# A change to a kernel

A Trainium2 kernel in raw Bass. Each change is traced through the code before it is run; then its result is given, and at the end why.

## The inputs

From the reference program:

~~~python
D_MODEL = 1024
BATCH = 1
SEQ = 256
DEPTH = 2
GRID_W = 64
D_GROUP = 256
N_GROUPS = 4
D_MIX = N_GROUPS * D_GROUP
HEAD_DIM = 64
CONV_A_WIDTH = 31
CONV_B_WIDTH = 3
SWA_Q_HEADS = D_GROUP // HEAD_DIM
SWA_KV_HEADS = 2
SWA_WINDOW = 128
SWA_BLOCK = 128
NA_HEADS = D_GROUP // HEAD_DIM
NA_KH_MAX = 8
NA_KW = 16
ROPE_THETA = 10000.0
EPS = 1e-6
NEG_INF = -1e30
SPLIT_SIZES = (
    D_GROUP, D_GROUP, D_GROUP,
    D_GROUP, D_GROUP, D_GROUP, D_GROUP,
    SWA_Q_HEADS * HEAD_DIM, SWA_KV_HEADS * HEAD_DIM,
    SWA_KV_HEADS * HEAD_DIM, D_GROUP,
    NA_HEADS * HEAD_DIM, NA_HEADS * HEAD_DIM,
    NA_HEADS * HEAD_DIM, D_GROUP,
)
D_IN = sum(SPLIT_SIZES)
D_MIX_2 = D_MODEL
FOX_WIDTH = D_MIX_2 // 4
DIL_WIDTH = D_MIX_2 // 4
HGRN_WIDTH = D_MIX_2 // 2
FOX_HEADS = FOX_WIDTH // HEAD_DIM
DIL_HEADS = DIL_WIDTH // HEAD_DIM
HGRN_EXPAND = 128
HGRN_HEADS = HGRN_WIDTH // HGRN_EXPAND
HGRN_VDIM = HGRN_WIDTH // HGRN_HEADS
HGRN_FDIM = HGRN_HEADS * HGRN_EXPAND
def setup_inputs(seed=0):
    out = dict(first_inputs(seed))
    for name, value in second_inputs(seed + 1).items():
        if name != "x":
            out[name + "_2"] = value
    return out
def setup_inputs(seed=0):
    import zlib
    import numpy as np
    out = dict(_drawn_inputs(seed))
    spreads = {}
    factors = {'conv_a_b': 4.641,
     'ln_a_g': 3.039,
     'ln_a_b': 8.0,
     'swa_sink': 8.0,
     'na_rpb': 5.955,
     'ffn1_norm_2': 4.644,
     'mix_norm_2': 4.104,
     'hgrn_lower_bounds_2': 31.968,
     'hgrn_out_norm_2': 22.678,
     'ffn2_norm_2': 5.581,
     'final_norm_2': 8.283}
    for name, (base, spread) in spreads.items():
        noise = np.random.default_rng([zlib.crc32(name.encode()), seed]).standard_normal(out[name].shape)
        drawn = base * np.exp(spread * noise) if base else spread * noise
        out[name] = jnp.asarray(drawn.astype(out[name].dtype))
    for name, factor in factors.items():
        out[name] = (out[name] * factor).astype(out[name].dtype)
    return out
~~~

## The kernel

This version passes the check below. Parts that the changes do not touch are left out, as marked.

~~~python
from contextlib import ExitStack
import numpy as np
import concourse.bass as bass
from concourse import mybir
F32 = mybir.dt.float32
F32R = mybir.dt.float32r
I32 = mybir.dt.int32
ACT = mybir.ActivationFunctionType
ALU = mybir.AluOpType
P = 128
TOKENS = 256
D = 1024
# ... lines 13 to 22 left out
PHASES = (("b1", 0), ("b1", 1), ("f1", 0), ("mix", 0), ("f2", 0), ("f1", 1), ("mix", 1), ("f2", 1))
# ... lines 24 to 58 left out
    mult = ((d >= 0) & (d <= 128)).astype(np.int64) + ((d >= 0) & (d % 4 == 0)) + ((d >= 0) & (d % 16 == 0))
# ... lines 60 to 91 left out
START = tuple(sum(TILES[p] for p, _ in PHASES[:n]) for n in range(len(PHASES) + 1))
# ... lines 93 to 95 left out
FUSED = PHASES.index(("f1", 0))
END = len(PHASES)
# ... lines 98 to 101 left out
FEEDS = [n for n, (kind, _) in enumerate(PHASES) if kind in ("f1", "f2")]
NORM = {n: n for n in range(END)}
NORM[END] = 11
MISC = {
    "b1": ("sum", "gate", "cq", "ck", "dq", "dk", "sC0a", "sC0b", "sD0a", "sD0b", "tC00", "tC01", "vC0", "sC1a", "sC1b",
# ... lines 107 to 115 stand in the diff
    def use(n, name, bank):
        plan[n, name] = bank, count[bank]
        count[bank] += 1
    for n, (kind, _) in enumerate(PHASES):
        for c in range(7 if kind in ("b1", "mix") else NFF):
# ... lines 121 to 146 left out
def program(nc, x_in, w_in, par_in, cst_in, lev_in, msk_in, pos_in, rpb_in, lng_in, lnb_in, out):
    ctx = ExitStack()
    def sb(name, shape, dt=F32, where=None):
        return (where or ctx).enter_context(nc.sbuf_tensor("s_" + name, shape, dt))
    def sem(name):
        return ctx.enter_context(nc.semaphore(name))
# ... lines 153 to 185 left out
    arena = ExitStack()
    hh = sb("hh", [P, NFT, TOKENS], F32R, arena)
    hl = sb("hl", [P, NFT, TOKENS], F32R, arena)
    gu = sb("gu", [P, 2, 2, TOKENS], F32, arena)
    sg = sb("sg", [P, 2, TOKENS], F32, arena)
# ... lines 191 to 199 stand in the diff
    ha = sb("ha", [P, 2, 256], F32, arena)
    hp = sb("hp", [P, 2, 286], F32, arena)
    acc = sb("acc", [P, 2, 256], F32, arena)
    an = sb("an", [P, 2, 256], F32, arena)
# ... lines 204 to 219 left out
    bacc = sb("bacc", [P, 2, 256], F32, arena)
    bz = sb("bz", [P, 2, 256], F32, arena)
    cdz = sb("cdz", [P, 2, 512], F32, arena)
    bst = sb("bst", [P, 2, 6], F32, arena)
# ... lines 224 to 230 stand in the diff
    y2r = [sb(f"y2r{j}", [P, 4, TOKENS], F32R, arena) for j in range(2)]
    fd = sb("fd", [P, 4, TOKENS], F32, arena)
    span = sb("span", [P, 4 * TOKENS], F32, arena)
    fg = sb("fg", [P, 2, 512], F32, arena)
# ... lines 235 to 240 left out
    ax = sb("ax", [P, 4, P], F32, arena)
    dj = sb("dj", [P, P], mybir.dt.bfloat16, arena)
    dia = sb("dia", [P, 2, 4], F32, arena)
    hs = sb("hs", [P, 2, 4], F32, arena)
    fqk = sb("fqk", [P, 2, 2, 4, 66], F32, arena)
    vv = sb("vv", [P, 2, 512], F32, arena)
    fqt = sb("fqt", [P, 4, TOKENS], F32, arena)
# ... lines 248 to 256 stand in the diff
    qd, kd = qkt[:, 0, :, :], qkt[:, 1, :, :]
    dlqk = fqk[:, :, :, :, :].rearrange("p t a h d -> p t (a h d)")[:, :, 0:512]
    ident = cst[:, CST["ident"]:CST["ident"] + P]
    sums_at = (ssum[:, :], rbc[:, 1, :])
# ... lines 261 to 266 left out
    def gain_of(n, k):
        if n == FUSED:
            return gfg[:, k:k + 1]
        return pcol("gain", 8 * GAIN[PHASES[n]] + k)
    plan = bank_plan()
    ld_gain, ld_par, ld_cst, ld_first = sem("ld_gain"), sem("ld_par"), sem("ld_cst"), sem("ld_first")
    ld_x = [sem(f"ld_x{q}") for q in range(4)]
    ld_w = [sem(f"ld_w{i}") for i in range(NR)]
    ld_ln, ld_nab, ld_lev, ld_late, st_out = sem("ld_ln"), sem("ld_nab"), sem("ld_lev"), sem("ld_late"), sem("st_out")
    main_done = sem("main_done")
    filled = {b: sem(f"filled{b}") for b in range(4, 8)}
    emptied = [sem(f"emptied{b}") for b in range(8)]
    high_done, low_done = sem("high_done"), sem("low_done")
    xh_done, xl_done, xs_done = sem("xh_done"), sem("xl_done"), sem("xs_done")
    sq_done, pair_done, sum_done, last_sq = sem("sq_done"), sem("pair_done"), sem("sum_done"), sem("last_sq")
    last_x, last_kept = sem("last_x"), sem("last_kept")
    ms_done, rms_step, rs_done, gfg_done = sem("ms_done"), sem("rms_step"), sem("rs_done"), sem("gfg_done")
    junk_done, gained = sem("junk_done"), sem("gained")
    sg_done, hb_done, hh_done, hl_done = sem("sg_done"), sem("hb_done"), sem("hh_done"), sem("hl_done")
    pads_done, nab_done, sig_done, conv_done = sem("pads_done"), sem("nab_done"), sem("sig_done"), sem("conv_done")
    bn_done, lnr_done, affine_done, act_a_done = sem("bn_done"), sem("lnr_done"), sem("affine_done"), sem("act_a_done")
    ya_done, cv_done, dv_done, rope_done = sem("ya_done"), sem("cv_done"), sem("dv_done"), sem("rope_done")
    yh_done, gate_c_done, gate_d_done = sem("yh_done"), sem("gate_c_done"), sem("gate_d_done")
    bcx_done, bconv_done, bsilu_done, yb_done = sem("bcx_done"), sem("bconv_done"), sem("bsilu_done"), sem("yb_done")
# ... lines 291 to 296 stand in the diff
    am_zero, ones_done = sem("am_zero"), sem("ones_done")
    fzt_done, fz_step, fz_act, cum_done = sem("fzt_done"), sem("fz_step"), sem("fz_act"), sem("cum_done")
    fsig_done, kk_done, dia_done = sem("fsig_done"), sem("kk_done"), sem("dia_done")
    span_done, level_ready, am_done = sem("span_done"), sem("level_ready"), sem("am_done")
    last_done = [sem(f"last_done{q}") for q in range(4)]
    rot_done, turned_done = sem("rot_done"), sem("turned_done")
    hsq_done, hrms_step, hgate_done, y2h_done = sem("hsq_done"), sem("hrms_step"), sem("hgate_done"), sem("y2h_done")
# ... lines 304 to 307 left out
    def out_done(n, q):
        return half(START[n] + (88 + 11 * q + 10 if PHASES[n][0] in ("f1", "f2") else 56 + 8 + 2 * q + 1), 1)
    def bank(n, name):
        return plan[n, name][0]
    def psum(n, name):
        return pb[plan[n, name][0]]
    def full(n, name):
        b, before = plan[n, name]
        return filled[b], before + 1
    def fill(n, name):
        return filled[plan[n, name][0]], 1
    def gone(n, name):
        b, before = plan[n, name]
        return emptied[b], before + 1
    def empty(n, name):
        return emptied[plan[n, name][0]], 1
# ... lines 324 to 333 left out
    def yh_count(n, name):
        kind, l = PHASES[n]
        return (4 * l + ("yC", "yD", "yA", "yB").index(name) if kind == "b1" else 8 + 2 * l + ("yF", "yL").index(name)) + 1
# ... lines 337 to 340 left out
    def flat(ap):
        return ap.rearrange("p a b -> p (a b)")
    def at_of(a):
        return at1 if a in "CD" else at2
    def keys_of(a, t):
        return TOKENS if a in "CD" else P * (t + 1)
    def score_place(n, a, t, h):
# ... lines 348 to 353 stand in the diff
    def pe_program(pe):
        at = [0]
        def claim(n, name):
            b, before = plan[n, name]
            if before:
                pe.wait_ge(emptied[b], before)
            return pb[b]
        def project_tokens(n, tile, c, k):
# ... lines 362 to 368 left out
            for t in range(2):
                ts = slice(P * t, P * (t + 1))
                o = (claim(n, ("in", c, t)) if k == 0 else psum(n, ("in", c, t)))[:, :]
# ... lines 372 to 417 left out
        def out_of_mixers(n, tile, i):
# ... lines 419 to 421 left out
            if q == 0:
# ... lines 423 to 426 left out
                else:
                    pe.wait_ge(*gone(n, {0: "yF", 2: "yL", 4: "g0", 6: "g1"}[ks[0]]))
# ... lines 429 to 437 left out
        def tiles(n, upto):
            kind = PHASES[n][0]
            while at[0] < START[n] + upto:
                tile = at[0]
                i = tile - START[n]
                if kind in ("b1", "mix"):
                    if i < 56:
                        project_tokens(n, tile, i // 8, i % 8)
                    else:
                        out_of_mixers(n, tile, i - 56)
                elif i < 88:
                    project_features(n, tile, i // 8, i % 8)
                else:
                    out_of_feed(n, tile, i - 88)
                at[0] += 1
# ... lines 453 to 456 left out
        def norm_sums(n, kinds):
# ... lines 458 to 462 left out
            for kind in range(kinds):
                for t in range(2):
                    c = 4 * kind + 2 * t
                    r = pe.matmul(o[:, c:c + 2], sums_at[kind][:, P * t:P * (t + 1)], ones, start=c == 0, stop=n != END,
                                  skip_group_check=True)
            if n != END:
                r.then_inc(*fill(n, "sum"))
        def spread(n, name, row, ready):
            pe.wait_ge(rms_step, ready)
            o = claim(n, name)
            for t in range(2):
                turn(o[:, P * t:P * (t + 1)], rs[:, row, t:t + 1].to_broadcast([P, P]), fill(n, name) if t else None)
        def score(n, a, t, q_of, k_of):
            nk = keys_of(a, t)
            for h in range(4):
                if h < 2:
                    claim(n, f"s{a}{t}" + "ab"[h])
                r = pe.matmul(score_place(n, a, t, h), q_of(h), k_of(h)[:, 0:nk], start=True, stop=True)
                if h > 1:
                    r.then_inc(*fill(n, f"s{a}{t}" + "ab"[h % 2]))
# ... lines 483 to 489 stand in the diff
                for h in range(4):
                    turn(o[:, P * h:P * (h + 1)], s[:, h, P * kt:P * (kt + 1)], fill(n, name) if h == 3 else None)
        def weigh(n, a, t, value):
            kts = keys_of(a, t) // P
            for kt in range(kts):
                pe.wait_ge(*gone(n, f"t{a}{t}{kt}"))
            o = claim(n, f"v{a}{t}")
            for h in range(4):
                for kt in range(kts):
# ... lines 499 to 504 stand in the diff
                for t in range(2):
                    turn(o[:, TOKENS * p + P * t:TOKENS * p + P * (t + 1)], src(t, p),
                         fill(n, name) if p == count - 1 and t else None)
        def mixers1(n):
            l = PHASES[n][1]
            pairs = lambda h: slice(64 * (h % 2), 64 * (h % 2) + 64)
            def score_c(t):
                score(n, "C", t, lambda h: cqt[pairs(h), h // 2, P * t:P * (t + 1)], lambda h: ckt[pairs(h), :])
            def score_d(t):
                score(n, "D", t, lambda h: dqt[pairs(h), h // 2, P * t:P * (t + 1)], lambda h: dkt[pairs(h), h // 2, :])
            value_c = lambda kt, h: cv[:, kt, 64 * (h % 2):64 * (h % 2) + 64]
            value_d = lambda kt, h: dv[:, kt, 64 * h:64 * h + 64]
# ... lines 517 to 520 left out
            turn_block(n, "gate", lambda t, p: ha[:, t, P * p:P * (p + 1)])
# ... lines 522 to 585 left out
        def mixers2(n):
# ... lines 587 to 589 left out
            def level(i):
                m = 1 << i
                pe.wait_ge(level_ready, 8 * l + i + 1)
                o = claim(n, f"m{i}")
                for h in range(4):
                    if m == P:
                        r = pe.matmul(o[:, hd(h)], kd[:, h, 0:P], qd[:, h, P:TOKENS], start=True, stop=True)
                        continue
                    for t in range(2):
                        keys, queries = kd[:, h, P * t:P * (t + 1)], qd[:, h, P * t:P * (t + 1)]
                        at = 2 * h + t
                        if m == 64:
                            r = pe.matmul(o[0:64, 64 * at:64 * (at + 1)], keys[:, 0:64], queries[:, 64:P], start=True, stop=True)
                        elif m == 32:
                            for k in (0, 64):
                                r = pe.matmul(o[k:k + 32, 32 * at:32 * (at + 1)], keys[:, k:k + 32], queries[:, k + 32:k + 64],
                                              start=True, stop=True)
                        else:
                            r = pe.matmul(o[:, 64 * at:64 * (at + 1)], keys, level_view(queries, m)[:, :, 1, :], start=True,
                                          stop=True)
                r.then_inc(*fill(n, f"m{i}"))
            value = lambda o: lambda kt, h: vv[:, kt, o + 64 * h:o + 64 * h + 64]
            def score_fox(t):
                score(n, "F", t, lambda h: fqt[0:66, h, P * t:P * (t + 1)], lambda h: fkt[0:66, h, :])
# ... lines 614 to 629 left out
            r.then_inc(*fill(n, "ff"))
# ... lines 631 to 644 left out
            pe.matmul(o[:, 4:8], tri, fz[:, 3, 1, :], start=False, stop=True).then_inc(*fill(n, "cum"))
            tiles(n, 12)
            pe.wait_ge(fsig_done, 2 * l + 2)
            for j in range(2):
                turn_block(n, f"f{j}", lambda t, p: fg[:, t, hd(2 * j + p)])
            for h in range(4):
# ... lines 651 to 654 left out
                turn_block(n, f"qk{h}", lambda t, p: (qq, kk)[p][:, t, hd(h)])
            tiles(n, 26)
            pe.wait_ge(*gone(n, ("in", 2, 1)))
            pe.wait_ge(*gone(n, "cum"))
            pe.wait_ge(ones_done, 2 * l + 2)
            for j in range(2):
                for p in range(2):
                    name = "f" + "qk"[j] + str(p)
                    o = claim(n, name)
                    for h in range(2):
# ... lines 665 to 719 stand in the diff
            for t in range(2):
                o = claim(n, f"o{t}")
                for h in range(4):
                    if t == 1:
                        pe.matmul(o[:, hd(h)], ax[:, h, :], hv[:, 0, hd(h)], start=True, stop=False)
                    r = pe.matmul(o[:, hd(h)], am[:, h, t, :], hv[:, t, hd(h)], start=t == 0, stop=True)
                r.then_inc(*fill(n, f"o{t}"))
            tiles(n, 63)
            pe.wait_ge(hgate_done, 8 * (l + 1))
            for j in range(2):
                turn_block(n, f"g{j}", lambda t, p: ho[:, t, P * (2 * j + p):P * (2 * j + p + 1)])
# ... lines 731 to 734 left out
        for n, (kind, _) in enumerate(PHASES):
# ... lines 736 to 743 left out
        for c in range(2 * TOKENS // P):
            if c % 2 == 0:
                pe.wait_ge(last_sq, c // 2 + 1)
            r = pe.matmul(o[:, 2 * (c % 2):2 * (c % 2) + 2], sq[:, 1, P * c:P * (c + 1)], ones, start=False, stop=c > 1,
                          skip_group_check=True)
        r.then_inc(*fill(END, "sum"))
        spread(END, "last", NORM[END], rms_count(END))
        spread(END, "last2", NORM[END], rms_count(END))
    def act_program(act):
        at = [0]
        def copy(o, src, scale=1.0):
            return act.activation(o, src, ACT.Copy, scale=scale)
        def split(n, upto):
            while at[0] < min(START[n] // TPU + upto, NUNITS):
                u = at[0]
                r, s, parts = u % NR, u % NS, TPU if u < SPLIT_UNITS else 1
                w = UNIT // parts
                if u >= NS:
                    act.wait_ge(main_done, 2 * TPU * (u - NS + 1))
                for c in range(parts):
                    if u == 0 and c:
                        act.wait_ge(ld_first, 16)
                    else:
                        act.wait_ge(ld_w[r], 16 * (u // NR + 1))
                    copy(wh[:, s, w * c:w * (c + 1)], wraw[:, r, w * c:w * (c + 1)]).then_inc(high_done, 1)
                at[0] += 1
        def input_high(n, q):
# ... lines 771 to 777 left out
            for k in (2 * q, 2 * q + 1):
                copy(x_block(xh, n, k), x[:, k, :], gain_of(n, k)).then_inc(xh_done, 1)
# ... lines 780 to 790 left out
        def next_input(n, at_units):
            for q in range(4):
# ... lines 793 to 796 left out
                else:
# ... lines 798 to 801 left out
                    copy(y[:, 2 * q + 1, :], x[:, 2 * q + 1, :], pcol("gl", 2 * q + 1)).then_inc(gained, 1)
            if n + 1 == END:
                act.wait_ge(*full(END, "last2"))
                copy(ssum[:, :], psum(END, "last2")[:, 0:TOKENS]).then_inc(last_kept, 1)
        def exponential(n, a, t):
            l = PHASES[n][1]
            nk, slot = keys_of(a, t), SLOT[a, t]
            st = at_of(a).stat
            for h in range(4):
                if h < 2:
                    act.wait_ge(low_s[a], low_count(l, t, h))
                else:
                    act.wait_ge(*gone(n, f"s{a}{t}" + "ab"[h % 2]))
                s = at_of(a).s[:, slot, h, 0:nk]
                act.activation(s, s, ACT.Exp, bias=st[:, slot, 0, h:h + 1], scale=-1.0,
                               accum_out=st[:, slot, 1, h:h + 1]).then_inc(exp_s[a], 1)
            if a == "C":
                act.wait_ge(sink_done, 2 * l + t + 1)
                act.activation(st[:, slot, 2, :], st[:, slot, 2, :], ACT.Exp).then_inc(exp_s[a], 1)
        def turned_weights(n, a, t, kt, before):
            name = f"t{a}{t}{kt}"
# ... lines 823 to 829 stand in the diff
        def mixers1(n):
            l = PHASES[n][1]
            r = lambda t: rs[:, NORM[n], t:t + 1]
# ... lines 833 to 837 left out
            def padded():
                act.wait_ge(*full(n, "gate"))
                copy(hp[:, :, 15:271], psum(n, "gate")[:, :].rearrange("p (c t) -> p c t", c=2)).then_inc(*empty(n, "gate"))
            def window_values():
                for t in range(2):
                    act.wait_ge(main_done, projected(n, 1, t))
                    copy(cv[:, t, :], psum(n, ("in", 1, t))[:, 384:512], r(t)).then_inc(cv_done, 1)
# ... lines 845 to 854 left out
            act.wait_ge(*full(n, "cq"))
            copy(flat(cqt[:, :, :]), psum(n, "cq")[:, :]).then_inc(*empty(n, "cq"))
            split(n, 17)
            for t in range(2):
# ... lines 859 to 861 left out
                copy(dqk[:, t, 256:512], o[:, 256:512], r(t)).then_inc(*empty(n, ("in", 2, t)))
            split(n, 18)
            act.wait_ge(*full(n, "dq"))
            copy(flat(dqt[:, :, :]), psum(n, "dq")[:, :]).then_inc(*empty(n, "dq"))
            act.wait_ge(*full(n, "dk"))
            copy(flat(dkt[:, :, :]), psum(n, "dk")[:, :]).then_inc(*empty(n, "dk"))
# ... lines 868 to 874 left out
            for t in range(2):
                act.wait_ge(main_done, projected(n, 3, t))
                copy(dv[:, t, :], psum(n, ("in", 3, t))[:, 0:256], r(t)).then_inc(dv_done, 1)
# ... lines 878 to 910 left out
            for t in range(2):
                act.wait_ge(main_done, projected(n, 5, t))
                copy(bcx[:, t, :], psum(n, ("in", 5, t))[:, 0:256], r(t)).then_inc(bcx_done, 1)
# ... lines 914 to 916 left out
            act.wait_ge(*full(n, "bx"))
            copy(bp[:, :, 1:257], psum(n, "bx")[:, :].rearrange("p (c t) -> p c t", c=2)).then_inc(*empty(n, "bx"))
# ... lines 919 to 937 left out
            copy(flat(y1[0][:, 2:4, :]), flat(bacc[:, :, :])).then_inc(yh_done, 1)
            next_input(n, (38, 39, 40, 41))
        def feed(n):
# ... lines 941 to 945 left out
            def hidden_high(c):
                for j in range(2):
                    act.wait_ge(hb_done, NFT * fi + 2 * c + j + 1)
                    copy(hh[:, 2 * c + j, :], hb[:, j, :]).then_inc(hh_done, 1)
            split(n, 10 if n == FUSED else 8)
            for name, slot in (("rbc", RBC_SLOT[n]),) + ((("gfx", 1),) if n == FUSED else ()):
                act.wait_ge(*full(n, name))
                copy(rbc[:, slot, :], psum(n, name)[:, 0:TOKENS]).then_inc(*empty(n, name))
# ... lines 954 to 965 left out
        def mixers2(n):
# ... lines 967 to 970 left out
            act.wait_ge(*full(n, "lb"))
            copy(lbb, psum(n, "lb")[:, :]).then_inc(*empty(n, "lb"))
            split(n, 6)
            act.wait_ge(*full(n, "ff"))
            copy(fzt[0:8, :], psum(n, "ff")[0:8, 0:TOKENS]).then_inc(fzt_done, 1)
            split(n, 7)
            act.wait_ge(*gone(n, "ff"))
# ... lines 978 to 994 left out
            for h in range(4):
                if h == 2:
                    split(n, 16)
                act.wait_ge(*full(n, f"qk{h}"))
                copy(qkt[:, :, h, :], psum(n, f"qk{h}")[:, :].rearrange("p (a b) -> p a b", a=2)).then_inc(*empty(n, f"qk{h}"))
            split(n, 17)
            for t in range(2):
                act.wait_ge(main_done, projected(n, 2, t))
                o = [psum(n, ("in", 2, t))[:, 256 * j:256 * (j + 1)].rearrange("p (h d) -> p h d", h=4) for j in range(2)]
                copy(fqk[:, t, 0, :, 0:64], o[0], rs8[:, NORM[n], t:t + 1])
                copy(fqk[:, t, 1, :, 0:64], o[1], r(t)).then_inc(*empty(n, ("in", 2, t)))
            split(n, 18)
# ... lines 1007 to 1022 stand in the diff
                o = psum(n, ("in", 4, t))
# ... lines 1024 to 1044 stand in the diff
                act.wait_ge(main_done, projected(n, 6, t))
                copy(hv[:, t, :], psum(n, ("in", 6, t))[:, :], r(t)).then_inc(*empty(n, ("in", 6, t)))
            y_high(n, "yL", y2, 2)
            split(n, 34)
# ... lines 1049 to 1056 left out
            for k in range(4):
                act.wait_ge(*full(n, f"g{k // 2}"))
                copy(y2r[0][:, k, :], psum(n, f"g{k // 2}")[:, TOKENS * (k % 2):TOKENS * (k % 2 + 1)],
# ... lines 1060 to 1079 left out
    def dve_program(dve):
        at = [0]
        def split(n, upto):
            while at[0] < min(START[n] // TPU + upto, NUNITS):
                u = at[0]
                r, s, parts = u % NR, u % NS, TPU if u < SPLIT_UNITS else 1
                w = UNIT // parts
                for c in range(parts):
                    dve.wait_ge(high_done, pieces(u) + c + 1)
                    part = slice(w * c, w * (c + 1))
                    dve.tensor_tensor(wl[:, s, part], wraw[:, r, part], wh[:, s, part].bitcast(F32),
                                      ALU.subtract).then_inc(low_done, 1)
                at[0] += 1
# ... lines 1093 to 1115 left out
        def mean_squares(n):
            i = NORM[n]
            sums = lambda kind: psum(n, "sum")[:, 4 * kind:4 * kind + 4].rearrange("p (t s) -> p t s", s=2)[:, :, 0]
            dve.wait_ge(*full(n, "sum"))
            if n == FUSED:
                dve.tensor_scalar(ms[:, i, :], sums(0), 1.0 / D, EPS, ALU.mult, ALU.add)
                dve.tensor_scalar(ms[:, 10, :], sums(1), 1.0 / D, None, ALU.mult).then_inc(*empty(n, "sum"))
            else:
                dve.tensor_scalar(ms[:, i, :], sums(0), 1.0 / D, EPS, ALU.mult, ALU.add).then_inc(*empty(n, "sum"))
        def scores_low(n, a, t, mask, scale, before, sink=None):
            l = PHASES[n][1]
            nk, slot, st = keys_of(a, t), SLOT[a, t], at_of(a).stat
            if before:
                dve.wait_ge(*full(n, before))
            for h in range(4):
                name = f"s{a}{t}" + "ab"[h % 2]
                if h < 2:
                    dve.wait_ge(*full(n, name))
                dve.tensor_tensor_reduce(
                    at_of(a).s[:, slot, h, 0:nk], score_place(n, a, t, h), mask(h), -scale,
# ... lines 1136 to 1142 left out
        def reciprocals(n, a, t):
            l = PHASES[n][1]
            slot, st = SLOT[a, t], at_of(a).stat
            dve.wait_ge(exp_s[a], exps(a, l, t))
            if a == "C":
# ... lines 1148 to 1153 stand in the diff
            dve.wait_ge(rec_s[a], 2 * l + t + 1)
            dve.tensor_tensor(
                o[:, t, :].rearrange("p (h d) -> p h d", h=4),
                psum(n, f"v{a}{t}")[:, 0:256].rearrange("p (h d) -> p h d", h=4),
                at_of(a).stat[:, SLOT[a, t], 3, :].unsqueeze(2).to_broadcast([P, 4, 64]), ALU.mult).then_inc(
                    *empty(n, f"v{a}{t}"))
        def y_low(n, name, parts, k):
            dve.wait_ge(yh_done, yh_count(n, name))
            dve.tensor_tensor(flat(parts[1][:, k:k + 2, :]), psum(n, name)[:, :], flat(parts[0][:, k:k + 2, :]).bitcast(F32),
                              ALU.subtract).then_inc(*empty(n, name))
        def lower_bounds_start():
            lb = [pcols("lb", 4 * j, 4) for j in range(2)]
            m, e0, e1, s = (lbt[:, j, :] for j in range(4))
            dve.wait_ge(ld_par, 16)
            dve.tensor_tensor(m, lb[0], lb[1], ALU.max).then_inc(lb_step, 1)
            dve.wait_ge(lb_step, 1)
            dve.tensor_tensor(e0, lb[0], m, ALU.subtract).then_inc(lb_step, 1)
            dve.tensor_tensor(e1, lb[1], m, ALU.subtract).then_inc(lb_step, 1)
# ... lines 1172 to 1199 left out
        def mixers1(n):
# ... lines 1201 to 1271 left out
            def layer_stats():
                o = psum(n, "conv")
                dve.wait_ge(*full(n, "conv"))
# ... lines 1275 to 1314 left out
            dve.wait_ge(*full(n, "ck"))
# ... lines 1316 to 1405 left out
            dve.wait_ge(*full(n, "bz"))
            dve.wait_ge(bconv_done, 6 * l + 6)
            dve.tensor_tensor(flat(bacc[:, :, :]), flat(bacc[:, :, :]), psum(n, "bz")[:, :], ALU.mult).then_inc(*empty(n, "bz"))
# ... lines 1409 to 1412 left out
        def feed(n):
            fi = FEEDS.index(n)
            def scaled(c):
                for j in range(2):
# ... lines 1417 to 1419 left out
                    dve.tensor_tensor(gu[:, j, :, :], psum(n, ("in", c, j))[:, :].rearrange("p (a b) -> p a b", a=2),
                                      rbc[:, RBC_SLOT[n], :].unsqueeze(1).to_broadcast([P, 2, TOKENS]), ALU.mult).then_inc(
# ... lines 1422 to 1456 left out
        def mixers2(n):
# ... lines 1458 to 1465 left out
            for t in range(2):
# ... lines 1467 to 1469 left out
                dve.scalar_tensor_tensor(fz[:, 0, t, :], o[:, 8 * t + 4:8 * t + 8], r(t), fz[:, 0, t, :], ALU.mult,
                                         ALU.add).then_inc(*(empty(n, "ff") if t else (fz_step, 1)))
            split(n, 7)
            dve.wait_ge(*gone(n, "ff"))
# ... lines 1474 to 1483 left out
            dve.wait_ge(*full(n, "cum"))
            dve.tensor_copy(fqk[:, :, 0, :, 64:65], c)
            dve.tensor_scalar(fqk[:, :, 1, :, 65:66], c, -1.0, None, ALU.mult).then_inc(*empty(n, "cum"))
            split(n, 11)
            dve.wait_ge(lb_done, 4)
            for h in range(4):
                name = f"f{h // 2}"
                dve.wait_ge(*full(n, name))
# ... lines 1492 to 1496 left out
            dve.wait_ge(*gone(n, "f0"))
            dve.wait_ge(*gone(n, "f1"))
# ... lines 1499 to 1515 left out
            dve.tensor_tensor(flat(qd), flat(qd), flat(fd[:, :, :]), ALU.mult).then_inc(level_ready, 1)
            split(n, 18)
            for p in range(2):
                dve.wait_ge(*full(n, f"fk{p}"))
                dve.tensor_copy(flat(fkt[0:66, 2 * p:2 * p + 2, :]), psum(n, f"fk{p}")[0:66, :]).then_inc(*empty(n, f"fk{p}"))
            def advance(i):
                m = 1 << i
                dve.wait_ge(*full(n, f"m{i}"))
                dve.wait_ge(level_ready, 8 * l + i + 1)
                dve.wait_ge(span_done, 6 * (l + 1))
                base = qkt[:, 0, 0, m:2 * m]
                both = bass.AP(base.tensor, base.offset, [list(base.ap[0]), [2 * m, 2 * TOKENS // m], [4 * TOKENS - m, 2], [1, m]])
                factor = fall(i).rearrange("p (b s) -> p b s", s=2).unsqueeze(3).to_broadcast([P, 2 * TOKENS // m, 2, m])
                dve.tensor_tensor(both, both, factor, ALU.mult).then_inc(level_ready, 1)
            def blocks(i):
                m = 1 << i
                name = f"m{i}"
                o = psum(n, name)
                dve.wait_ge(*full(n, name))
                if i == 0:
                    dve.wait_ge(am_zero, l + 1)
                    dve.wait_ge(ld_late, 32)
                else:
                    dve.wait_ge(*gone(n, f"m{i - 1}"))
                a = am[:, :, :, :].rearrange("p h t q -> p (h t) q")
                if m == 64:
                    dve.tensor_copy(a[0:64, :, 64:P], o[0:64, :].rearrange("p (b q) -> p b q", b=8)).then_inc(*empty(n, name))
                elif m == 32:
                    for k in (0, 64):
                        dve.tensor_copy(a[k:k + 32, :, k + 32:k + 64], o[k:k + 32, 0:256].rearrange("p (b q) -> p b q", b=8)).then_inc(
                            *(empty(n, name) if k else (am_done, 1)))
                else:
                    b = lambda ap: ap.rearrange("p a (b i) -> p a b i", i=m)
                    dve.copy_predicated(
                        a.rearrange("p a (b s i) -> p a b s i", s=2, i=m)[:, :, :, 1, :],
                        b(msk[:, 4 - i, :].unsqueeze(1).to_broadcast([P, 8, 64])),
                        b(o[:, :].rearrange("p (a q) -> p a q", a=8))).then_inc(*empty(n, name))
            def turned_weights(a, t, before):
                name = f"t{a}{t}0"
# ... lines 1555 to 1561 stand in the diff
                scores_low(n, "L", t, lambda h: cview("dil", P * (t + 1), P * (1 - t)), 1.0, f"tF{t}{t}")
            def turn_dilated(t):
                heads = dlqk[:, t, :].rearrange("p (h d) -> p h d", d=64)
                x1, x2 = heads[:, :, 0:8], heads[:, :, 8:16]
                cos = cosd[:, t:t + 1, :].to_broadcast([P, 8, 8])
                sin = sind[:, t:t + 1, :].to_broadcast([P, 8, 8])
# ... lines 1568 to 1575 left out
                dve.tensor_tensor(x2, tmp[2], tmp[3], ALU.add).then_inc(turned_done, 1)
            def head_values(t):
                dve.wait_ge(*full(n, f"o{t}"))
                for h in range(4):
# ... lines 1580 to 1635 stand in the diff
            head_values(1)
            split(n, 34)
            dve.wait_ge(hrms_step, 2 * l + 2)
            for t in range(2):
# ... lines 1640 to 1665 left out
        dve.wait_ge(*full(END, "last"))
# ... lines 1667 to 1671 left out
    def pool_program(pool):
        def add_squares(n):
            for q in range(3 if n == END else 4):
                for kind in range(kinds_of(n)):
# ... lines 1676 to 1678 left out
                    if q == 0:
                        if n:
                            pool.wait_ge(*full(n - 1, "sum"))
# ... lines 1682 to 1689 left out
        def root(n):
            i = NORM[n]
            half_power = cview("negh", 2)
            pool.wait_ge(*gone(n, "sum"))
# ... lines 1694 to 1697 left out
            if n == FUSED:
                r1, m2 = rs[:, 10, :], ms[:, 10, :]
                pool.tensor_copy(r1, rs[:, i, :]).then_inc(rms_step, 1)
                pool.wait_ge(rms_step, n + 2)
                pool.tensor_tensor(m2, m2, r1, ALU.mult).then_inc(rms_step, 1)
                pool.wait_ge(rms_step, n + 3)
                pool.tensor_tensor(m2, m2, r1, ALU.mult).then_inc(rms_step, 1)
                pool.wait_ge(rms_step, n + 4)
                pool.tensor_scalar(m2, m2, EPS, None, ALU.add).then_inc(rms_step, 1)
                pool.wait_ge(rms_step, n + 5)
                pool.tensor_tensor(m2, m2, half_power, ALU.pow).then_inc(rms_step, 1)
                pool.wait_ge(rms_step, n + 6)
                pool.tensor_tensor(rs[:, i, :], m2, r1, ALU.mult).then_inc(rms_step, 1)
# ... lines 1711 to 1714 left out
        def mixers1(n):
# ... lines 1716 to 1739 left out
            pool.tensor_tensor(an[:, :, :], an[:, :, :], ln[:, 0:1, :].to_broadcast([P, 2, 256]), ALU.mult).then_inc(affine_done, 1)
            pool.wait_ge(affine_done, 2 * l + 1)
            pool.tensor_tensor(an[:, :, :], an[:, :, :], ln[:, 1:2, :].to_broadcast([P, 2, 256]), ALU.add).then_inc(affine_done, 1)
        def rotation():
# ... lines 1744 to 1754 left out
            pool.tensor_tensor(a, freq[:, :].unsqueeze(1).to_broadcast([P, 2, 8]),
                               posf[:, :].unsqueeze(2).to_broadcast([P, 2, 8]), ALU.mult).then_inc(turn_step, 1)
# ... lines 1757 to 1791 left out
        def mixers2(n):
# ... lines 1793 to 1798 left out
            pool.wait_ge(*gone(n, "lb"))
# ... lines 1800 to 1808 left out
        pool.tensor_tensor(gfg[:, :], pcols("gf", 0, 8), pcols("gain", 8 * GAIN["f1", 0], 8), ALU.mult).then_inc(gfg_done, 1)
# ... lines 1810 to 1824 left out
        pool.tensor_tensor(yq, yq, ssum[:, :].unsqueeze(1).to_broadcast([P, 2, TOKENS]), ALU.mult).then_inc(last_done[1], 1)
    def sp_program(sp):
        def load_x(q):
            sp.dma_start(flat(x[:, 2 * q:2 * q + 2, :]), x_in[:, NCOL * q:NCOL * (q + 1)]).then_inc(ld_x[q], 16)
# ... lines 1829 to 1832 left out
        def load_bias(n):
            if n:
                sp.wait_ge(*gone(n - 1, ("out", 3)))
            sp.dma_start(nab[:, :, :, :].rearrange("p a b c -> p (a b c)"), rpb_in[PHASES[n][1]]).then_inc(ld_nab, 16)
# ... lines 1837 to 1846 left out
        for u in range(NR, NUNITS):
# ... lines 1848 to 1850 left out
            elif u == 28:
                sp.dma_start(flat(msk[:, :, :]), msk_in[:, :]).then_inc(ld_late, 16)
# ... lines 1853 to 1855 left out
        for q in (0, 2, 1, 3):
            sp.wait_ge(last_done[q], 1)
            sp.dma_start(out[:, NCOL * q:NCOL * (q + 1)], flat(y[:, 2 * q:2 * q + 2, :])).then_inc(st_out, 16)
# ... lines 1859 to 1924 left out
def pack_parameters(a):
# ... lines 1926 to 1943 left out
    ff = a["w_in_2"][:, :, B2_AT["ff"]:B2_AT["ff"] + 4]
# ... lines 1945 to 1978 left out
~~~

## The check

Each version is built for the chip and then run in the instruction-level simulator with its race detector on. The run must end, and the outputs must be finite and agree with the reference within bounds. A version can fail by a data race, a semaphore race, a deadlock, NaN or inf, wrong values, a read of memory that it has not written, or a refusal by the build. The simulator fills memory that was never written with NaN and refuses most reads of bytes that still belong to an earlier tile.

## Change 1, to the kernel above

~~~diff
--- before.py
+++ after.py
@@ -107,9 +107,9 @@
            "tD00", "tD01", "vD0", "sD1a", "sD1b", "tC10", "tC11", "vC1", "tD10", "tD11", "vD1", "yC", "yD", "conv",
            "bx", "yA", "bz"),
     "f": ("sum", "rbc"),
-    "mix": ("lb", "ff", "sum", "cum", "f0", "f1", "qk0", "qk1", "qk2", "qk3", "fq0", "fq1", "fk0", "fk1", "m0", "sF0a",
-            "sF0b", "m1", "m2", "tF00", "m3", "vF0", "sF1a", "sF1b", "m4", "tF10", "tF11", "m5", "vF1", "m6", "yF", "m7",
-            "lq", "lk", "sL0a", "sL0b", "tL00", "vL0", "sL1a", "sL1b", "tL10", "tL11", "vL1", "yL", "o0", "o1", "g0", "g1"),
+    "mix": ("lb", "ff", "sum", "cum", "f0", "f1", "qk0", "qk1", "qk2", "qk3", "fq0", "fq1", "fk0", "fk1", "sF0a", "sF0b",
+            "m0", "tF00", "sF1a", "sF1b", "m1", "tF10", "tF11", "m2", "yF", "m3", "lq", "lk", "m4", "sL0a", "sL0b", "m5",
+            "tL00", "sL1a", "sL1b", "m6", "tL10", "tL11", "m7", "yL", "o0", "o1", "g0", "g1"),
 }
 def bank_plan():
     plan, count, pair, turn = {}, [0] * 8, 0, 0
@@ -191,9 +191,9 @@
     hb = sb("hb", [P, 2, TOKENS], F32, arena)
     arena.close()
     class Attention:
-        def __init__(self, where, name):
+        def __init__(self, where, name, slots):
             self.s = sb(name + "_s", [P, 2, 4, TOKENS], F32, where)
-            self.pt = sb(name + "_pt", [P, 2, 4, P], F32, where)
+            self.pt = sb(name + "_pt", [P, slots, 4, P], F32, where)
             self.stat = sb(name + "_stat", [P, 2, 4, 4], F32, where)
     arena = ExitStack()
     y1 = [sb(f"y1{j}", [P, 8, TOKENS], F32R, arena) for j in range(2)]
@@ -224,7 +224,7 @@
     bmv = sb("bmv", [P, 2, 2], F32, arena)
     lnr = sb("lnr", [P, 2], F32, arena)
     nsk = sb("nsk", [P, 4], F32, arena)
-    at1 = Attention(arena, "at1")
+    at1 = Attention(arena, "at1", 2)
     arena.close()
     arena = ExitStack()
     y2 = [sb(f"y2{j}", [P, 4, TOKENS], F32R, arena) for j in range(2)]
@@ -248,9 +248,8 @@
     fkt = sb("fkt", [P, 4, TOKENS], F32, arena)
     fz = sb("fz", [P, 4, 2, 4], F32, arena)
     rt = kk[:, 0, :].rearrange("p (n h i) -> p n h i", n=4, i=8)
-    fo = sb("fo", [P, 2, 256], F32, arena)
-    fzt = fo[:, 0, :]
-    at2 = Attention(arena, "at2")
+    fzt = sb("fzt", [P, TOKENS], F32, arena)
+    at2 = Attention(arena, "at2", 3)
     y = at2.s[:, :, :, :].rearrange("p a h k -> p (a h) k")
     arena.close()
     lbb = qkt[:, 0, 0:2, :].rearrange("p b c -> p (b c)")
@@ -291,6 +290,7 @@
     sink_done, den_done = sem("sink_done"), sem("den_done")
     low_s = {a: sem("low_s" + a) for a in "CDFL"}
     exp_s = {a: sem("exp_s" + a) for a in "CDFL"}
+    norm_s = {a: sem("norm_s" + a) for a in "FL"}
     rec_s = {a: sem("rec_s" + a) for a in "CDFL"}
     lb_step, lb_exp, lb_done = sem("lb_step"), sem("lb_exp"), sem("lb_done")
     ffw_high, ffw_done, turn_step, turn_sin = sem("ffw_high"), sem("ffw_done"), sem("turn_step"), sem("turn_sin")
@@ -348,6 +348,8 @@
         nk = keys_of(a, t)
         return psum(n, f"s{a}{t}" + "ab"[h % 2])[:, nk * (h // 2):nk * (h // 2 + 1)]
     SLOT = {("C", 0): 0, ("D", 0): 1, ("C", 1): 0, ("D", 1): 1, ("F", 0): 0, ("F", 1): 1, ("L", 0): 0, ("L", 1): 1}
+    def turned_slot(a, t, kt):
+        return 2 if a in "FL" and t == 0 else kt
     EXP_PER = {"C": 5, "D": 4, "F": 4, "L": 4}
     def exps(a, l, t):
         return EXP_PER[a] * (2 * l + t + 1)
@@ -483,7 +485,10 @@
         def turn_weights(n, a, t):
             l = PHASES[n][1]
             s = at_of(a).s[:, SLOT[a, t], :, :]
-            pe.wait_ge(exp_s[a], exps(a, l, t) - (1 if a == "C" else 0))
+            if a in "FL":
+                pe.wait_ge(norm_s[a], 2 * l + t + 1)
+            else:
+                pe.wait_ge(exp_s[a], exps(a, l, t) - (1 if a == "C" else 0))
             for kt in range(keys_of(a, t) // P):
                 name = f"t{a}{t}{kt}"
                 o = claim(n, name)
@@ -499,6 +504,20 @@
                     r = pe.matmul(o[:, 64 * h:64 * (h + 1)], at_of(a).pt[:, kt, h, :], value(kt, h), start=kt == 0,
                                   stop=kt == kts - 1)
             r.then_inc(*fill(n, f"v{a}{t}"))
+        def weigh_turned(n, a, value):
+            for t in range(2):
+                for kt in range(t + 1):
+                    pe.wait_ge(*gone(n, f"t{a}{t}{kt}"))
+            o = claim(n, "y" + a)
+            for t in range(2):
+                for p in range(2):
+                    for kt in range(t + 1):
+                        for e in range(2):
+                            h = 2 * p + e
+                            r = pe.matmul(o[64 * e:64 * (e + 1), TOKENS * p + P * t:TOKENS * p + P * (t + 1)], value(kt, h),
+                                          at_of(a).pt[:, turned_slot(a, t, kt), h, :], start=kt == 0, stop=kt == t,
+                                          skip_group_check=True)
+            r.then_inc(*fill(n, "y" + a))
         def turn_block(n, name, src, count=2):
             o = claim(n, name)
             for p in range(count):
@@ -665,55 +684,41 @@
                         for t in range(2):
                             turn(o[0:66, TOKENS * h + P * t:TOKENS * h + P * (t + 1)], fqk[:, t, j, 2 * p + h, :],
                                  fill(n, name) if h and t else None)
-            tiles(n, 27)
-            level(0)
             tiles(n, 29)
             for name in ("fq0", "fq1", "fk0", "fk1"):
                 pe.wait_ge(*gone(n, name))
             score_fox(0)
+            level(0)
+            tiles(n, 34)
+            turn_weights(n, "F", 0)
+            score_fox(1)
             level(1)
-            tiles(n, 31)
+            tiles(n, 39)
+            turn_weights(n, "F", 1)
             level(2)
-            tiles(n, 33)
-            turn_weights(n, "F", 0)
+            tiles(n, 41)
+            pe.wait_ge(*gone(n, ("in", 3, 1)))
+            weigh_turned(n, "F", value(0))
             level(3)
-            tiles(n, 35)
-            pe.wait_ge(*gone(n, ("in", 3, 1)))
-            weigh(n, "F", 0, value(0))
-            score_fox(1)
-            level(4)
-            tiles(n, 37)
-            turn_weights(n, "F", 1)
-            level(5)
-            tiles(n, 39)
-            weigh(n, "F", 1, value(0))
-            level(6)
-            tiles(n, 41)
-            pe.wait_ge(*gone(n, "vF0"))
-            pe.wait_ge(*gone(n, "vF1"))
-            turn_block(n, "yF", lambda t, p: fo[:, t, P * p:P * (p + 1)])
-            level(7)
             tiles(n, 45)
             pe.wait_ge(turned_done, 4 * l + 4)
             turn_block(n, "lq", lambda t, p: dlqk[:, t, P * p:P * (p + 1)])
             turn_block(n, "lk", lambda t, p: dlqk[:, t, 256 + P * p:256 + P * (p + 1)])
-            tiles(n, 49)
+            level(4)
+            tiles(n, 48)
             pe.wait_ge(*gone(n, "lq"))
             pe.wait_ge(*gone(n, "lk"))
             score_dil(0)
-            tiles(n, 52)
+            level(5)
+            tiles(n, 51)
             turn_weights(n, "L", 0)
-            tiles(n, 53)
-            weigh(n, "L", 0, value(256))
             score_dil(1)
+            level(6)
             tiles(n, 55)
             turn_weights(n, "L", 1)
-            tiles(n, 56)
-            weigh(n, "L", 1, value(256))
+            level(7)
             tiles(n, 57)
-            pe.wait_ge(*gone(n, "vL0"))
-            pe.wait_ge(*gone(n, "vL1"))
-            turn_block(n, "yL", lambda t, p: fo[:, t, P * p:P * (p + 1)])
+            weigh_turned(n, "L", value(256))
             pe.wait_ge(*gone(n, ("in", 6, 1)))
             pe.wait_ge(*gone(n, "m6"))
             pe.wait_ge(*gone(n, "m7"))
@@ -823,7 +828,7 @@
             act.wait_ge(*full(n, name))
             if before:
                 act.wait_ge(*full(n, before))
-            copy(at_of(a).pt[:, kt, :, :].rearrange("p h q -> p (h q)"), psum(n, name)[:, :]).then_inc(*empty(n, name))
+            copy(at_of(a).pt[:, turned_slot(a, t, kt), :, :].rearrange("p h q -> p (h q)"), psum(n, name)[:, :]).then_inc(*empty(n, name))
         def y_high(n, name, parts, k):
             act.wait_ge(*full(n, name))
             copy(flat(parts[0][:, k:k + 2, :]), psum(n, name)[:, :]).then_inc(yh_done, 1)
@@ -1007,16 +1012,16 @@
             for p in range(2):
                 act.wait_ge(*full(n, f"fq{p}"))
                 copy(flat(fqt[0:66, 2 * p:2 * p + 2, :]), psum(n, f"fq{p}")[0:66, :]).then_inc(*empty(n, f"fq{p}"))
-            split(n, 20)
+            split(n, 19)
             exponential(n, "F", 0)
             split(n, 21)
             for t in range(2):
                 act.wait_ge(main_done, projected(n, 3, t))
                 copy(vv[:, t, :], psum(n, ("in", 3, t))[:, :], r(t)).then_inc(*empty(n, ("in", 3, t)))
-            split(n, 23)
+            split(n, 22)
             exponential(n, "F", 1)
-            turned_weights(n, "F", 1, 1, "vF0")
             split(n, 25)
+            turned_weights(n, "F", 1, 1, None)
             act.wait_ge(*full(n, "fk1"))
             for t in range(2):
                 act.wait_ge(main_done, projected(n, 4, t))
@@ -1024,21 +1029,21 @@
                 copy(dlqk[:, t, 0:256], o[:, 0:256], rs8[:, NORM[n], t:t + 1])
                 copy(dlqk[:, t, 256:512], o[:, 256:512], r(t)).then_inc(*empty(n, ("in", 4, t)))
             y_high(n, "yF", y2, 0)
-            act.wait_ge(*full(n, "m7"))
-            copy(flat(ax[:, :, :]), psum(n, "m7")[:, :]).then_inc(*empty(n, "m7"))
             split(n, 27)
             act.wait_ge(*full(n, "lq"))
             copy(flat(fqt[:, 0:2, :]), psum(n, "lq")[:, :]).then_inc(*empty(n, "lq"))
             split(n, 29)
+            exponential(n, "L", 0)
             act.wait_ge(*full(n, "f1"))
             for t in range(2):
                 act.wait_ge(main_done, projected(n, 5, t))
                 act.activation(fg[:, t, :], psum(n, ("in", 5, t))[:, :], ACT.Sigmoid, scale=r(t)).then_inc(*empty(n, ("in", 5, t)))
-            split(n, 30)
-            exponential(n, "L", 0)
+            split(n, 31)
+            exponential(n, "L", 1)
             split(n, 32)
-            exponential(n, "L", 1)
-            turned_weights(n, "L", 1, 1, "vL0")
+            turned_weights(n, "L", 1, 1, "yF")
+            act.wait_ge(*full(n, "m7"))
+            copy(flat(ax[:, :, :]), psum(n, "m7")[:, :]).then_inc(*empty(n, "m7"))
             split(n, 33)
             act.wait_ge(dia_done, 8 * (l + 1))
             for t in range(2):
@@ -1148,6 +1153,13 @@
                 dve.tensor_tensor(st[:, slot, 1, :], st[:, slot, 1, :], st[:, slot, 2, :], ALU.add).then_inc(den_done, 1)
                 dve.wait_ge(den_done, 2 * l + t + 1)
             dve.reciprocal(st[:, slot, 3, :], st[:, slot, 1, :]).then_inc(rec_s[a], 1)
+        def normalise(n, a, t):
+            l = PHASES[n][1]
+            reciprocals(n, a, t)
+            s = at_of(a).s[:, SLOT[a, t], :, 0:keys_of(a, t)]
+            dve.wait_ge(rec_s[a], 2 * l + t + 1)
+            dve.tensor_tensor(s, s, at_of(a).stat[:, SLOT[a, t], 3, :].unsqueeze(2).to_broadcast([P, 4, keys_of(a, t)]),
+                              ALU.mult).then_inc(norm_s[a], 1)
         def weighed(n, a, t, o):
             l = PHASES[n][1]
             dve.wait_ge(*full(n, f"v{a}{t}"))
@@ -1555,7 +1567,7 @@
                 dve.wait_ge(*full(n, name))
                 if before:
                     dve.wait_ge(*full(n, before))
-                dve.tensor_copy(at2.pt[:, 0, :, :].rearrange("p h q -> p (h q)"), psum(n, name)[:, :]).then_inc(*empty(n, name))
+                dve.tensor_copy(at2.pt[:, turned_slot(a, t, 0), :, :].rearrange("p h q -> p (h q)"), psum(n, name)[:, :]).then_inc(*empty(n, name))
             def low_fox(t):
                 scores_low(n, "F", t, lambda h: cview("near", P * (t + 1), P * (2 - t)), 1.0, None)
             def low_dil(t):
@@ -1580,56 +1592,50 @@
                     i = dve.scalar_tensor_tensor(ho[:, t, hd(h)], hv[:, t, hd(h)], dia[:, t, h:h + 1],
                                                  psum(n, f"o{t}")[:, hd(h)], ALU.mult, ALU.add)
                 i.then_inc(*empty(n, f"o{t}"))
-            split(n, 19)
+            split(n, 20)
+            low_fox(0)
             advance(0)
             blocks(0)
-            split(n, 20)
-            low_fox(0)
+            split(n, 21)
+            normalise(n, "F", 0)
+            split(n, 22)
+            turned_weights("F", 0, None)
+            low_fox(1)
             advance(1)
             blocks(1)
-            split(n, 21)
+            split(n, 24)
+            normalise(n, "F", 1)
+            split(n, 25)
+            turned_weights("F", 1, None)
             advance(2)
-            reciprocals(n, "F", 0)
             blocks(2)
-            split(n, 22)
-            turned_weights("F", 0, None)
-            advance(3)
-            blocks(3)
-            split(n, 23)
-            weighed(n, "F", 0, fo)
-            low_fox(1)
-            advance(4)
-            blocks(4)
-            split(n, 24)
-            reciprocals(n, "F", 1)
-            turned_weights("F", 1, "vF0")
-            advance(5)
-            blocks(5)
-            split(n, 25)
-            weighed(n, "F", 1, fo)
-            advance(6)
-            blocks(6)
+            split(n, 26)
             dve.wait_ge(turn_sin, 2)
             dve.wait_ge(dia_done, 8 * (l + 1))
             turn_dilated(0)
             turn_dilated(1)
             y_low(n, "yF", y2, 0)
-            split(n, 27)
+            advance(3)
+            blocks(3)
+            split(n, 28)
             dve.wait_ge(*full(n, "lk"))
             dve.tensor_copy(flat(fkt[:, 0:2, :]), psum(n, "lk")[:, :]).then_inc(*empty(n, "lk"))
+            advance(4)
+            blocks(4)
             split(n, 29)
             low_dil(0)
+            advance(5)
+            blocks(5)
             split(n, 30)
-            reciprocals(n, "L", 0)
-            turned_weights("L", 0, "vF1")
+            normalise(n, "L", 0)
             split(n, 31)
-            dve.wait_ge(*full(n, "yF"))
-            weighed(n, "L", 0, fo)
+            turned_weights("L", 0, "yF")
             low_dil(1)
+            advance(6)
+            blocks(6)
             split(n, 32)
-            reciprocals(n, "L", 1)
-            turned_weights("L", 1, "vL0")
-            weighed(n, "L", 1, fo)
+            normalise(n, "L", 1)
+            turned_weights("L", 1, "yF")
             y_low(n, "yL", y2, 2)
             head_values(0)
             split(n, 33)
~~~

### Trace

1. The hunks, in order.
   - MISC "mix": reorders PSUM names and drops vF0, vF1, vL0, vL1.
   - Attention: `slots` sets the size of `pt`; at1 keeps 2, at2 gets 3.
   - `fo` goes and `fzt` becomes its own [P, 256] tensor.
   - New semaphores `norm_s["F"]` and `norm_s["L"]`.
   - `turned_slot`: F and L at t=0 use slot 2, all else uses kt.
   - `turn_weights`: F and L wait on `norm_s` instead of `exp_s`.
   - `weigh_turned`: writes yF or yL directly, features by tokens.
   - PE mixers2: new order of scores, turns, levels and tiles.
   - ACT `turned_weights`: new `pt` slot.
   - ACT mixers2: `split` arguments change (20 to 19 before the F0 exponential), exponentials move, and the `ax` copy moves later.
   - DVE `normalise`: new, multiplies `s` in place.
   - DVE `turned_weights`: new `pt` slot.
   - DVE mixers2: new order; `low_fox(0)` now follows `split(n, 20)` and precedes `advance(0)`.

2. Does the MISC order match the order of PE claims? PE claims sF0a, sF0b, m0, tF00, sF1a, sF1b, m1, tF10, tF11, m2, yF, m3, lq, lk, m4, sL0a, sL0b, m5, tL00, sL1a, sL1b, m6, tL10, tL11, m7, yL, o0, o1. The tuple lists the same sequence. The bank rule inside `bank_plan` is left out, but the per-bank counts rise in the order of the claims.

3. Space. Per partition, `fo` gives back 2·256·4 = 2048 bytes, `fzt` takes 1024 and the third `pt` slot takes 4·128·4 = 2048. The growth is 1024 bytes. The total cannot be formed from the printed lines.

4. `weigh_turned`: is accumulation kept intact? For t=1, p=0 the order is (kt0,e0) start, (kt0,e1) start, (kt1,e0), (kt1,e1). The Trainium skill's PSUM page says that a first matmul clears bits over the bank only in the 32-partition quadrants it writes. e=0 writes partitions 0-63 and e=1 writes 64-127, so the e1 start leaves e0's open group alone. Groups at other columns are already finished when a later start clears their bits, and their data stays. The output is 64 by 128 fp32; lhsT is [128, 64] and rhs is [128, 128], both in SBUF. Feature 64e+d of pair p lands in columns 256p+128t, the layout that `turn_block` gave from `fo`. The values hold.

5. Who writes each `pt` slot before it is read? DVE writes slot 2 from tF00 and slot 0 from tF10; ACT writes slot 1 from tF11. `weigh_turned` waits `gone` for all three. The L writes wait `full(n, "yF")`, which the last F matmul posts, so no slot is overwritten early.

6. `normalise`: exps(F, 0, 0) = 4, exps(F, 0, 1) = 8. The reciprocal posts `rec_s`, the multiply waits 2l+t+1, and its end posts `norm_s`, for which PE waits with the same count. `low_dil(t)` waits for tF00 or tF11 before it overwrites the slot of `s`. The data side is ordered.

7. Next come the `split` arguments, because ACT and DVE meet there. ACT's `split` writes `wh` and posts `high_done` piece by piece. DVE's `split` waits `dve.wait_ge(high_done, pieces(u) + c + 1)` for the same unit u. So DVE cannot finish `split(n, k)` until ACT has run unit START[n]//TPU + k − 1. Any ACT instruction waiting for DVE work placed after `split(n, k)` must therefore stand after ACT's own `split(n, k)` or a later one.

8. The F pairs with exponentials, before the change: ACT had `split(n, 20)` then F0, and DVE had `split(n, 20)` then `low_fox(0)`; ACT 23 against DVE 23 for F1. Both meet the condition.

9. After the change, F1: ACT `split(n, 22)` then `exponential(n, "F", 1)`; DVE `split(n, 22)`, `turned_weights`, `low_fox(1)`. 22 against 22 closes. L0: ACT 29, DVE 29. L1: ACT 31, DVE 31. These close too.

10. F0: ACT runs
    `split(n, 19)`
    `exponential(n, "F", 0)`
    `split(n, 21)`.
    DVE runs
    `split(n, 20)`
    `low_fox(0)`.
    With base B = START[n]//TPU, ACT has done units up to B+18 when it reaches the exponential. There, for h=0, it executes `act.wait_ge(low_s[a], low_count(l, t, h))`. DVE, in `split(n, 20)`, must do u = B+19: it waits `high_done` at pieces(B+19)+1. ACT posts that only in `split(n, 21)`, after the exponential.

11. Could ACT already be past B+19? Its `at` counter advances only in `split`, and the preceding calls printed in mixers2 are 6, 7, 16, 17, 18. The look-ahead in `next_input` runs units of the next phase early, but its printed arguments for b1 reach only 41. The feed's arguments are left out; they would have to run 20 units into mix to matter. Could the cap `NUNITS` cut DVE's loop short? Phase 3 is mix 0, with four phases following, so the cap is far away.

12. Could `low_s["F"]` be met otherwise? The F semaphore is separate from C, D and L, and in layer 0 `low_fox(0)` is the first F caller of `scores_low`. The increment lines are left out, but they sit in that function, which DVE has not entered for F. `low_count` is also left out; a count of zero would make ACT read scores not yet written, so it has to be at least 1.

13. Can PE break the circle? PE runs `tiles(n, 29)` then `score_fox(0)`, and neither posts `high_done` nor `low_s`. So ACT waits for DVE's `low_fox(0)`, DVE waits for ACT's unit B+19, and PE ends up waiting at `turn_weights(n, "F", 0)` for `norm_s`.

14. The remaining places, briefly. The `ax` copy after `turned_weights(n, "L", 1, 1, "yF")` follows PE's order of tL11 then m7. `advance(i)` still precedes `level(i+1)` on every printed pair. Neither touches the circle.

15. Weighing. The arithmetic, the slots and the PSUM groups hold on the printed lines. The F0 exponential in the first mix phase closes a two-engine cycle: ACT's split stops at 19 while DVE needs 20 before producing what ACT awaits. It depends on fixed program order, not on timing, so it is met on every schedule. The forecast is a hang in mix 0, before any wrong value could appear.

Verdict before the run: it deadlocks (chance of passing: 4 in 100).

### Result

The version deadlocked.

~~~text
DeadlockException: Deadlock detected!
simulate(): machine quiescent with 24 timeline(s) still parked — deadlock:
  core 0 I-1839: parked on SemWait { wait: SyncWait { sync_type: semaphore, id: 175, ant_name: Some("low_sF"), wait_mode: sem_ge_imm, wait_value: Some(1), wait_reg: None }, receive_overhead_ns: 8 }
  core 0 I-383: parked on SemWait { wait: SyncWait { sync_type: semaphore, id: 132, ant_name: Some("low_done"), wait_mode: sem_ge_imm, wait_value: Some(161), wait_reg: None }, receive_overhead_ns: 0 }
  core 0 I-4399: parked on SemWait { wait: SyncWait { sync_type: semaphore, id: 131, ant_name: Some("high_done"), wait_mode: sem_ge_imm, wait_value: Some(161), wait_reg: None }, receive_overhead_ns: 7 }
[cut]
~~~

## Trying a fix

Step 10 found this. `low_sF` at 1 is ACT's F0 wait; `high_done` at 161 is DVE's for unit B+19. The `low_done` wait is likely SP's refill, downstream. Lowering DVE's call to 19 keeps ACT's new split and adds no wait. The message is cut.

~~~diff
--- before.py
+++ after.py
@@ -1593,5 +1593,5 @@
                                                  psum(n, f"o{t}")[:, hd(h)], ALU.mult, ALU.add)
                 i.then_inc(*empty(n, f"o{t}"))
-            split(n, 20)
+            split(n, 19)
             low_fox(0)
             advance(0)
~~~

DVE now needs only units that ACT split before its F0 exponential, so `low_fox(0)` can post what ACT awaits. ACT then reaches `split(n, 21)`, which feeds DVE's next call. The pairs 22, 29 and 31 already close. Counts and space do not change. The remaining risk is a hidden fault: the unprinted ring depth and bank rule may close another circle, or the SBUF reuse may race. Chance of passing: 85 in 100.

The patched version passed the check.

The run confirms that the F0 circle is gone and that no second fault showed in the simulator; the patched version was not run on a chip. The patch cures the fault and adds no wait. It gives up DVE's one unit of look-ahead before `low_fox(0)`: that unit now follows `blocks(0)`, in `split(n, 21)`. Naming SP's refill for `low_done` guessed at left-out lines. On the printed lines, putting ACT's `split(n, 20)` back before the F0 exponential would open the same circle.

## Why change 1 failed

The rule comes from the code: where ACT waits for DVE work that follows DVE's `split(n, k)`, ACT's own split must have reached k first. Before the change both engines had `split(n, 20)` ahead of F0, and that equality protected the wait. The waits do not depend on timing, so a chip would hang too (not run); the Trainium skill's page on debugging hangs names unsatisfiable semaphore waits as a usual cause.

The trace in hindsight. Steps 7 and 10 decided it, and they hold. Recounted: 2048 bytes freed against 1024 and 2048 added gives a growth of 1024; the exps for F are 4 and 8; the splits pair at 22, 29 and 31.

Step 11 rested on left-out lines for the feed's look-ahead, and step 12 on the unprinted `low_count`. The result settles both, since ACT had not run ahead and the awaited count is 1. Step 13 places PE at `turn_weights(n, "F", 0)`; the cut message does not show it. The patched version's pass also supports steps 2 to 6 in the simulator, though no run tested those hunks alone.

To carry over. When look-ahead conversions are renumbered on one engine, check for each ACT wait on a DVE result, direct or through another engine, that ACT's `split` argument before it is at least that of DVE's `split` before the instruction that posts it. The direct hand-over of `high_done` does not ask for the converse: in the patched version DVE's `y_low(n, "yL", y2, 2)` stands after its `split(n, 32)`, while ACT's `y_high(n, "yL", y2, 2)` stands after `split(n, 33)`.
